# fp32 transformer layer: self-attention, memory attention, gated feed-forward

A Trainium2 kernel in Tile, and a series of changes to it. Each change is traced through the code, then its result is given.

The fp32 operands of the large products are split by `split` into a high part and a remainder in float32r, and TensorE forms each such product from three matmuls into PSUM. Attention, the memory attention and the feed-forward follow one another; the feed-forward works on 2 x 2 blocks with the seven products of `PRODUCTS`, whose partial sums share PSUM tiles by role, and the gate-up results go through `f_d` in HBM to the down blocks. Weights stream through the three-slot tags `ws`, `wh` and `wl`, while tagged pools in SBUF hold activations, scores and small statistics. TensorE and the SP queue keep program order through `manual_schedule`; other ready work may move, ordered by tracked reads and writes and by the release of tile slots. Residuals, layer norms and the gating run on VectorE, ScalarE and GpSimd.

## The inputs

The reference program's inputs, by name, type and shape:

~~~text
x: float32 [1, 512, 2048]
mem: float32 [1, 256, 2048]
w_in: float32 [1, 2048, 4608]
sinks: float32 [1, 16]
g_swa: float32 [1, 1024]
g_sb: float32 [1, 1024]
w_o: float32 [1, 2048, 2048]
ln1_g: float32 [1, 2048]
ln1_b: float32 [1, 2048]
w_q_mem: float32 [1, 2048, 2048]
w_kv_mem: float32 [1, 2048, 4096]
w_o_mem: float32 [1, 2048, 2048]
ln2_g: float32 [1, 2048]
ln2_b: float32 [1, 2048]
w_gate_up: float32 [1, 2048, 11264]
w_down: float32 [1, 5632, 2048]
ln3_g: float32 [1, 2048]
ln3_b: float32 [1, 2048]
~~~

## The kernel

This version passes the check below. Parts that the changes do not touch are left out, as marked.

~~~python
from contextlib import ExitStack
import numpy as np
import concourse.bass as bass
import concourse.tile as tile
from concourse import mybir
from concourse._compat import with_exitstack
F32 = mybir.dt.float32
F32R = mybir.dt.float32r
AF = mybir.ActivationFunctionType
ALU = mybir.AluOpType
AX = mybir.AxisListType
P = 128
S = 512
D = 2048
NCH = D // P
NT = S // P
M = 256
FF = 5632
NFT = FF // P
ALPHA = 2.0 ** 0.25
LN_EPS = 1e-5
RMS_EPS = 1e-6
MEM_SCALE = 512.0 ** -0.5
NB = FF // 512
DOWN = [8, 8, 6]
EARLY = 3
LOADS = 2
SIDE4 = 4
LAG = 2
SIDE = 2
SIDE2 = 2
SIDE3 = 2
AHEAD = 2
TURN = 2
def a_head(j, half):
    return 4 * (2 * (j // 4) + half) + j % 4
@with_exitstack
def layer(ctx, tc, io, out):
    nc = tc.nc
    ctx.enter_context(nc.allow_non_contiguous_dma(reason="layout"))
    ctx.enter_context(tc.manual_schedule(engines={mybir.EngineType.PE, mybir.EngineType.SP}))
    PS = bass.MemoryType.PSUM
    const = ctx.enter_context(tc.tile_pool(name="const", bufs=1))
    px = ctx.enter_context(tc.tile_pool(name="px", bufs=4))
    pm = ctx.enter_context(tc.tile_pool(name="pm", bufs=14))
    pt = ctx.enter_context(tc.tile_pool(name="pt", bufs=2))
    pg = ctx.enter_context(tc.tile_pool(name="pg", bufs=4))
    pw = ctx.enter_context(tc.tile_pool(name="pw", bufs=3))
    sm = ctx.enter_context(tc.tile_pool(name="sm", bufs=2))
    banks = ctx.enter_context(ExitStack())
    def open_banks(k):
        banks.close()
        return banks.enter_context(tc.tile_pool(name=f"ps{k}", bufs=1, space=PS, reuse_waits="tile"))
    ps = open_banks(0)
    dram = ctx.enter_context(tc.tile_pool(name="dram", bufs=1, space=bass.MemoryType.DRAM))
    def xtile(half, shape, name, dt=F32R):
        return px.tile(shape, dt, tag=f"x{half}", name=name)
    def mtile(shape, name, dt=F32R):
        return pm.tile(shape, dt, tag="m", name=name)
    def ttile(role, shape, name, dt=F32):
        return pt.tile(shape, dt, tag=f"t{role}", name=name)
    def gtile(shape, name, dt=F32):
        return pg.tile(shape, dt, tag="g", name=name)
    def otile(name, dt=F32):
        return sm.tile([P, 512], dt, tag="o", name=name, bufs=4)
    def f32(ap):
        return ap.bitcast(F32)
    def ps_z(name):
        return ps.tile([P, 2, 512], F32, tag="z", name=name, bufs=2)
    def ps_lin(name):
        return ps.tile([P, 512], F32, tag="lin", name=name, bufs=2)
    def ps_tr(name):
        return ps.tile([P, 512], F32, tag="tr", name=name)
    def ps_av(name):
        return ps.tile([P, 512], F32, tag="av", name=name)
    def four_banks(i, name):
        if i % 2 == 0:
            a, b = ps_z(f"{name}a"), ps_z(f"{name}b")
            return [a[:, 0], b[:, 0], a[:, 1], b[:, 1]]
        return [ps_lin(f"{name}a"), ps_lin(f"{name}b"), ps_tr(f"{name}c"), ps_av(f"{name}d")]
    def split(hi, lo, src):
        nc.scalar.copy(hi, src)
        return nc.vector.tensor_tensor(lo, src, f32(hi), op=ALU.subtract)
    def urgent(f, *args, **kw):
        with tc.high_priority():
            f(*args, **kw)
    def stage(src, name):
        st = pw.tile([P, 1024], F32, tag="ws", name=f"{name}s")
        nc.sync.dma_start(st, src)
        return st
    def unit(src, name):
        st = stage(src, name)
        hi = pw.tile([P, 1024], F32R, tag="wh", name=f"{name}h")
        lo = pw.tile([P, 1024], F32R, tag="wl", name=f"{name}l")
        latest[0] = split(hi, lo, st).ins
        return hi, lo
    latest = [None]
    def mm3(acc, lhs, rhs, first, last):
        lh, ll = lhs
        rh, rl = rhs
        nc.tensor.matmul(acc, lh, rh, start=first, stop=False)
        nc.tensor.matmul(acc, lh, rl, start=False, stop=False)
        nc.tensor.matmul(acc, ll, rh, start=False, stop=last)
    def both(operands):
        heads = [operands(h, cs(h, 64)) for h in range(2)]
        for i, j in ((0, 0), (0, 1), (1, 0)):
            for acc, lhs, rhs in heads:
                nc.tensor.matmul(acc, lhs[i], rhs[j], start=(i, j) == (0, 0), stop=i == 1)
    def at(pair, *idx):
        return pair[0][idx], pair[1][idx]
    ALL = slice(None)
    def cs(i, w):
        return slice(i * w, (i + 1) * w)
    nc.scalar.preload_act_table_set("natural_log_exp_and_others")
    ident = const.tile([P, P], F32, name="ident")
    dmt = const.tile([P, 2, 256], F32, name="dmt")
    bd = const.tile([P, P], F32R, name="bd")
    nsink = const.tile([P, 16], F32, name="nsink")
    gq = const.tile([P, 16], F32, name="gq")
    ones = const.tile([P, 1], F32, name="ones")
    nc.gpsimd.memset(ones, 1.0)
    def load_consts():
        bdf = otile("bdf")[:, :P]
        snk = otile("snk")[:, :16]
        nc.sync.dma_start(ident, io["ident"])
        nc.sync.dma_start(dmt, io["dmt"])
        nc.sync.dma_start(bdf, io["bd"])
        nc.vector.tensor_copy(bd, bdf)
        nc.sync.dma_start(snk, io["sinks"].partition_broadcast(P))
        nc.vector.tensor_scalar_mul(nsink, snk, -1.0)
        nc.sync.dma_start(gq, io["g_mix"])
    xh = [xtile(i // 2, [P, 4, 512], f"xh{i}") for i in range(4)]
    xl = [xtile(i // 2, [P, 4, 512], f"xl{i}") for i in range(4)]
    def xc(c):
        return xh[c // 4][:, c % 4], xl[c // 4][:, c % 4]
    vb = [(mtile([P, 1024], f"vbh{t}"), mtile([P, 1024], f"vbl{t}")) for t in range(NT)]
    va = (mtile([P, NT, 256], "vah"), mtile([P, NT, 256], "val"))
    for nb in range(2):
        acc = four_banks(nb, f"v{nb}")
        for u in range(8):
            if nb == 0 and u == 0:
                st, ws = pw.tile([P, 2, 512], F32, tag="ws", name="x0s"), pw.tile([P, 1024], F32, tag="ws", name="wvb0s")
                w = pw.tile([P, 1024], F32R, tag="wh", name="wvb0h"), pw.tile([P, 1024], F32R, tag="wl", name="wvb0l")
# ... lines 144 to 190 left out
    def load_mem():
        mh = [xtile(0, [P, 8, M], f"mh{i}") for i in range(2)]
        ml = [xtile(0, [P, 8, M], f"ml{i}") for i in range(2)]
        for u in range(4):
            st = stage(io["memT"][u], f"mem{u}").rearrange("p (c n) -> p c n", c=4)
            sl = slice((u % 2) * 4, (u % 2) * 4 + 4)
            split(mh[u // 2][:, sl], ml[u // 2][:, sl], st)
        mem["c"] = lambda c: (mh[c // 8][:, c % 8], ml[c // 8][:, c % 8])
    def mem_project(src, name, dst):
        mc = mem["c"]
        for o in range(16):
# ... lines 202 to 210 left out
    def mem_values():
        load_mem()
        th = [xtile(1, [P, 8, M], f"mvh{i}") for i in range(2)]
        tl = [xtile(1, [P, 8, M], f"mvl{i}") for i in range(2)]
        mem["v"] = lambda c: (th[c // 8][:, c % 8], tl[c // 8][:, c % 8])
        yield from mem_project(io["w_mv"], "mv", mem["v"])
    mix_d = dram.tile([8, P, 1024], F32, name="mix_d")
    class Head:
        def __init__(self, i):
            self.i = i
            self.o = None
# ... lines 222 to 249 left out
    class Stick:
        def __init__(self, p, n, head, avs):
            self.p, self.n, self.head, self.avs = p, n, head, avs
            self.needs = [("kb", p), ("qb", p)]
# ... lines 254 to 279 left out
        def parts(self):
            p, n = self.p, self.n
            def turn(kk):
                if kk == 0:
                    self.pth = ttile(2, [P, 1024], f"pbh{p}_{n}", F32R)
                    self.ptl = ttile(3, [P, 1024], f"pbl{p}_{n}", F32R)
                nn = min(2, n + 1 - kk)
                tr = ps_tr(f"trb{p}_{n}_{kk}")
                for i in range(nn):
                    for h in range(2):
                        nc.tensor.transpose(tr[:, cs(2 * i + h, P)], self.a[:, h, cs(kk + i, P)], ident)
                sl = slice(kk * 256, (kk + nn) * 256)
                urgent(split, self.pth[:, sl], self.ptl[:, sl], tr[:, :nn * 256])
            def values(kk):
                if kk == 0 and n % 2 == 0:
                    self.avs[n // 2] = ps_av(f"avb{p}_{n}")
                av = self.avs[n // 2]
                for kt in range(kk, min(kk + 2, n + 1)):
                    sl = slice(kt * 256, kt * 256 + 256)
                    mm3(av[:, cs(n % 2, 256)], at(vb[kt], ALL, cs(p, P)), (self.pth[:, sl], self.ptl[:, sl]),
                        kt == 0, kt == n)
                if n % 2 == 1 and kk + 2 >= n:
                    urgent(self.head.take, av, n // 2)
            kks = range(0, n + 1, 2)
            return [lambda kk=kk: turn(kk) for kk in kks] + [lambda kk=kk: values(kk) for kk in kks]
    class Window:
        def __init__(self, j, st, head):
            self.j, self.st, self.head = j, st, head
            self.needs = [("ka", j // 4), ("qa", j)]
        def scores(self):
# ... lines 310 to 312 left out
            for b in range(2):
                n = 2 * st + b
                keys = slice(max(n - 1, 0) * P, max(n - 1, 0) * P + 256)
                both(lambda h, r: (z[:, h, cs(b, 256)], at(q, r, cs(n, P)), at(k, r, keys)))
            s = mtile([P, 2, 512], f"sa{j}_{st}", F32)
            s4 = s.rearrange("p h (b n) -> p (h b) n", b=2)
            for h in range(2):
                dist = dmt if st == 0 else dmt[:, 1:2].to_broadcast([P, 2, 256])
                slope = 2.0 ** (-8.0 * (a_head(j, h) + 1) / 16)
                nc.vector.scalar_tensor_tensor(
                    s[:, h].rearrange("p (b n) -> p b n", b=2), dist, -float(np.float32(slope)),
                    z[:, h].rearrange("p (b n) -> p b n", b=2), op0=ALU.mult, op1=ALU.add)
            mx = sm.tile([P, 4], F32, tag="mx", name=f"mx{j}_{st}")
            nm = sm.tile([P, 4], F32, tag="nm", name=f"nm{j}_{st}")
            rs = sm.tile([P, 4], F32, tag="rs", name=f"rs{j}_{st}")
            mx2 = mx.rearrange("p (h b) -> p h b", b=2)
            nm2 = nm.rearrange("p (h b) -> p h b", b=2)
            nc.vector.tensor_reduce(mx, s4, axis=AX.X, op=ALU.max)
            nsk = nsink[:, 2 * j:2 * j + 2].unsqueeze(2).to_broadcast([P, 2, 2])
            nc.vector.scalar_tensor_tensor(nm2, mx2, -1.0, nsk, op0=ALU.mult, op1=ALU.min)
            for i in range(4):
                nc.scalar.activation(s4[:, i], s4[:, i], AF.Exp, bias=nm[:, i:i + 1], accum_out=rs[:, i:i + 1])
            nc.vector.tensor_tensor(mx2, nm2, nsk, op=ALU.subtract)
            nc.scalar.activation(mx, mx, AF.Exp)
            nc.vector.tensor_tensor(rs, rs, mx, op=ALU.add)
            nc.vector.reciprocal(rs, rs)
            nc.vector.tensor_tensor(s4, s4, rs.unsqueeze(2).to_broadcast([P, 4, 256]), op=ALU.mult)
            self.s = s
        def parts(self):
            j, st = self.j, self.st
            def kts(b):
                n = 2 * st + b
                return [0] if n == 0 else [n - 1, n]
            def turn(b):
                s = self.s
                if b == 0:
                    self.pth = ttile(2, [P, 1024], f"pah{j}_{st}", F32R)
                    self.ptl = ttile(3, [P, 1024], f"pal{j}_{st}", F32R)
                tr = ps_tr(f"tra{j}_{st}_{b}")
                for i in range(len(kts(b))):
                    for h in range(2):
                        nc.tensor.transpose(tr[:, cs(2 * i + h, P)], s[:, h, b * 256 + i * P:b * 256 + (i + 1) * P], ident)
                w = len(kts(b)) * 256
                urgent(split, self.pth[:, b * 512:b * 512 + w], self.ptl[:, b * 512:b * 512 + w], tr[:, :w])
# ... lines 357 to 367 left out
    class Filler:
        def __init__(self):
            self.todo = []
            self.done = 0
        def add(self, gen):
            self.todo.append(gen)
        def run(self, n):
            while n > 0 and self.todo:
                try:
                    next(self.todo[0])
                    n -= 1
                    self.done += 1
                except StopIteration:
                    self.todo.pop(0)
        def until(self, key):
            while key not in proj:
                self.run(1)
        def drain(self):
            while self.todo:
                self.run(1)
# ... lines 388 to 429 left out
    def kt(c):
        return kth[c // 4][:, c % 4], ktl[c // 4][:, c % 4]
# ... lines 432 to 434 left out
    def load_mix(u):
        st = stage(mix_d[u], f"mix{u}").rearrange("p (c n) -> p c n", c=2)
        split(mixh[u], mixl[u], st)
# ... lines 438 to 441 left out
    vo_d = dram.tile([4, 4, P, 1024], F32, name="vo_d")
# ... lines 443 to 463 left out
    def steps(name, src, groups, partial, first_half_early):
        a, b = {}, {}
        def load(tiles, make, blk, g):
            def f():
                tiles[g] = make(g)
                nc.sync.dma_start(tiles[g], src(blk, g))
            return f
        def a_tile(g):
            return gtile([P, 1024], f"{name}a{g}")
        def b_tile(g):
            return ttile(2 + g % 2, [P, 1024], f"{name}b{g}")
        def st_tile(g):
            return pw.tile([P, 1024], F32, tag="ws", name=f"{name}s{g}")
        def hilo(src_):
            hi = pw.tile([P, 1024], F32R, tag="wh", name=f"{name}h")
            lo = pw.tile([P, 1024], F32R, tag="wl", name=f"{name}l")
            latest[0] = split(hi, lo, src_).ins
            return hi, lo
        def add(dst, x):
            nc.vector.tensor_tensor(dst, dst, x, op=ALU.add)
        def summed(dst, x, g):
            def f():
                add(dst[g], x[g])
                return hilo(dst[g])
            return f
        def plain(x, g, then=None):
            def f():
                w = hilo(x[g])
                if then:
                    add(then[g], x[g])
                return w
            return f
# ... lines 496 to 523 left out
    def weights():
        queue = []
        def make():
            return queue.pop(0)()
        for product in block_products:
# ... lines 529 to 536 left out
    def gate_up(n):
        return lambda b, g: io["w_gu"][n, b, g]
    def down(n, g0):
        return lambda b, g: io["w_dn"][n, b, g0 + g]
# ... lines 541 to 543 left out
    block_products = [(f"gu{n}", gate_up(n), 4, n < EARLY, False) for n in gu_order] + [
        (f"dn{i}_{n}", down(n, starts[i] // 2), DOWN[i] // 2, False, (i, n) == (len(DOWN) - 1, 1)) for i in range(len(DOWN)) for n in range(2)]
    def all_weights():
        for n in coming():
            yield unit(*n)
        yield from weights()
    source = all_weights()
    ahead = []
    def next_unit():
        while len(ahead) <= AHEAD:
            w = next(source, None)
            if w is None:
                break
            ahead.append(w)
        return ahead.pop(0)
    x0 = [xtile(0, [P, 2, 1024], f"x0_{t}", F32) for t in range(NT)]
    y = [[x0[t][:, i] for i in range(2)] for t in range(NT)]
    def ycol(t, nb):
        return y[t][nb // 2][:, cs(nb % 2, 512)]
    def residual(t, nb, acc):
        urgent(nc.vector.scalar_tensor_tensor, ycol(t, nb), ycol(t, nb), ALPHA, acc, op0=ALU.mult, op1=ALU.add)
    stats = {}
    def bn(name, t, nb):
        if (name, t) not in stats:
            stats[name, t] = sm.tile([P, 4, 6], F32, tag="bst", name=f"{name}st{t}", bufs=4)
        nc.vector.bn_stats(stats[name, t][:, nb], ycol(t, nb))
    for nb in range(4):
        acc = four_banks(nb, f"wo{nb}")
        for u in range(8):
            w = next_unit()
            for c in range(2):
                for t in range(NT):
                    k = 2 * u + c
                    lhs = (mixh[u][:, c, cs(t, P)], mixl[u][:, c, cs(t, P)])
                    mm3(acc[t], lhs, at(w, ALL, cs(c, 512)), k == 0, k == 15)
            if nb == 0:
                nc.sync.dma_start(y[u % 4][u // 4], io["x_nat"][u % 4, u // 4])
        for t in range(NT):
            residual(t, nb, acc[t])
            bn("n1", t, nb)
    def load_gb(gname, bname, tile_of=gtile):
        g = [tile_of([P, 1024], f"{gname}{i}", F32) for i in range(2)]
        b = [tile_of([P, 1024], f"{bname}{i}", F32) for i in range(2)]
        for i in range(2):
            nc.sync.dma_start(g[i], io[gname][cs(i, 1024)].partition_broadcast(P))
            nc.sync.dma_start(b[i], io[bname][cs(i, 1024)].partition_broadcast(P))
        return g, b
    def measure(name, ts, nbs):
        for t in ts:
            for nb in nbs:
                bn(name, t, nb)
            yield
    def layer_norm(t, name, gb, shared=(), to=None):
        yield from normalise(t, *moments(t, name), gb, shared, to)
        if to:
            y[t] = to
    def moments(t, name):
        mv = sm.tile([P, 4], F32, tag="mv", name=f"{name}mv{t}", bufs=4)
        nc.vector.bn_aggr(mv[:, 0:2], stats[name, t])
        mu, v, r0, r1 = (mv[:, i:i + 1] for i in range(4))
        nc.vector.tensor_scalar_add(v, v, LN_EPS)
        nc.scalar.activation(r0, v, AF.Ln)
        nc.scalar.activation(r0, r0, AF.Exp, scale=-0.5)
        nc.vector.scalar_tensor_tensor(r1, r0, v, r0, op0=ALU.mult, op1=ALU.mult)
        nc.vector.tensor_scalar(r1, r1, -0.5, 1.5, op0=ALU.mult, op1=ALU.add)
        nc.vector.tensor_tensor(r0, r0, r1, op=ALU.mult)
        return mu, r0
    def normalise(t, mu, r0, gb, shared, to):
        g, b = gb
        if shared:
            neg = sm.tile([P, 4], F32, tag="nm", name=f"neg{t}")[:, :1]
            nc.gpsimd.tensor_scalar_mul(neg, mu, -1.0)
        for nb in range(4):
            yc = ycol(t, nb)
            yn = to[nb // 2][:, cs(nb % 2, 512)] if to else yc
            gc, bc = g[nb // 2][:, cs(nb % 2, 512)], b[nb // 2][:, cs(nb % 2, 512)]
            if nb in shared:
                nc.scalar.activation(yn, yc, AF.Identity, bias=neg)
                nc.gpsimd.tensor_tensor(yn, yn, gc, op=ALU.mult)
                nc.scalar.mul(yn, yn, r0)
                nc.gpsimd.tensor_tensor(yn, yn, bc, op=ALU.add)
                continue
            nc.vector.scalar_tensor_tensor(yn, yc, mu, gc, op0=ALU.subtract, op1=ALU.mult)
            yield
            nc.vector.scalar_tensor_tensor(yn, yn, r0, bc, op0=ALU.mult, op1=ALU.add)
            yield
    def transposed(name):
        hh, hl = {}, {}
        def put(t, nb, bank):
            if nb not in hh:
                hh[nb] = xtile(nb // 2, [P, 4, 512], f"{name}h{nb}")
                hl[nb] = xtile(nb // 2, [P, 4, 512], f"{name}l{nb}")
            tr = bank(f"{name}tr{t}_{nb}")
            for c in range(4):
                o = (nb % 2) * 512 + c * P
                nc.tensor.transpose(tr[:, cs(c, P)], y[t][nb // 2][:, o:o + P], ident)
            urgent(split, hh[nb][:, :, cs(t, P)], hl[nb][:, :, cs(t, P)], tr.rearrange("p (c n) -> p c n", c=4))
            yield
        return put, lambda c: (hh[c // 4][:, c % 4], hl[c // 4][:, c % 4])
    def ps_z1(name):
        return ps_z(name)[:, 0]
    spare = [ps_tr, ps_av, ps_lin, ps_lin]
    def free_bank(name):
        spare.append(spare.pop(0))
        return spare[-1](name)
    class Side(Filler):
        def run(self, n):
            if self.todo:
                with tc.issue_after(latest[0]):
                    super().run(n)
# ... lines 654 to 676 left out
    for nb in range(2, 4):
        for t in range(NT):
            side.add(put(t, nb, free_bank))
    pth, ptl = {}, {}
    def keys(hp, i2):
        name = f"kq{hp}_{i2}"
        banks = (ps_lin, ps_lin), (ps_tr, ps_av)
        acc = [bank(f"{name}_{i}") for i, bank in enumerate(banks[i2 % 2])]
        spare[:] = banks[1 - i2 % 2]
        kh, kl = mtile([P, 2, 512], f"{name}h"), mtile([P, 2, 512], f"{name}l")
        for hh in range(2):
            w = next_unit()
            for i in range(2):
                for c in range(4):
                    o = c * 256 + i * P
                    mm3(acc[i][:, cs(hh, M)], at(w, ALL, slice(o, o + P)), kt(4 * (2 * hp + hh) + c), c == 0, c == 3)
            if hp == 0 and hh == 0:
                side.run(1)
        for i in range(2):
            urgent(split, kh[:, i], kl[:, i], acc[i])
        return kh, kl
    def soft(hp, t, sc):
        sc = sc.rearrange("p (h m) -> p h m", h=2)
        pr = otile(f"pr{hp}_{t}").rearrange("p (h m) -> p h m", h=2)
        nm = sm.tile([P, 2], F32, tag="nm", name=f"mnm{hp}_{t}")
        rs = sm.tile([P, 2], F32, tag="rs", name=f"mrs{hp}_{t}")
        nc.vector.tensor_reduce(nm, sc, axis=AX.X, op=ALU.max)
        nc.vector.tensor_scalar_mul(nm, nm, -MEM_SCALE)
        for i in range(2):
            nc.scalar.activation(pr[:, i], sc[:, i], AF.Exp, bias=nm[:, i:i + 1], scale=MEM_SCALE,
                                 accum_out=rs[:, i:i + 1])
        nc.vector.reciprocal(rs, rs)
        nc.vector.tensor_tensor(pr, pr, rs.unsqueeze(2).to_broadcast([P, 2, M]), op=ALU.mult)
        def turn(tr):
            for i in range(2):
                for m in range(2):
                    nc.tensor.transpose(tr[:, cs(2 * i + m, P)], pr[:, i, cs(m, P)], ident)
            for i in range(2):
                h = 2 * hp + i
                if h not in pth:
                    pth[h], ptl[h] = mtile([P, 2, 512], f"pmh{h}"), mtile([P, 2, 512], f"pml{h}")
                urgent(split, pth[h][:, :, cs(t, P)], ptl[h][:, :, cs(t, P)],
                       tr[:, cs(i, 256)].rearrange("p (m n) -> p m n", m=2))
        return turn
    turns = []
    def scores(acc, i2, kq, ts):
        for t in ts:
            for c in range(2):
                k = 2 * i2 + c
                mm3(acc[t], at(hc(k), ALL, cs(t, P)), at(kq, ALL, c), k == 0, k == 15)
# ... lines 727 to 743 left out
    def pmem(h, c, t):
        return pth[h][:, c, cs(t, P)], ptl[h][:, c, cs(t, P)]
    gb2 = load_gb("ln2_g", "ln2_b")
    y_d = dram.tile([2, 2, P, 4, 512], F32, name="y_d")
    early_d = dram.tile([EARLY, 2, P, 2, 512], F32, name="early_d")
    f_d = dram.tile([len(DOWN), 7, 2, P, 2048], F32, name="f_d")
    raw = {}
    blocks = {}
    def put(t, nb, bank):
        key = (t // 2, nb // 2)
        if key not in raw:
            raw[key] = xtile(1, [P, 8, 256], f"hr{key[0]}{key[1]}", F32)
        tr = bank(f"h2tr{t}_{nb}")
        for c in range(4):
            o = (nb % 2) * 512 + c * P
            nc.tensor.transpose(tr[:, cs(c, P)], y[t][nb // 2][:, o:o + P], ident)
        c0 = (nb % 2) * 4
        urgent(nc.scalar.copy, raw[key][:, c0:c0 + 4, cs(t % 2, P)], tr.rearrange("p (c n) -> p c n", c=4))
        yield
    def block(name, tile_of):
        hi, lo = tile_of(name + "h"), tile_of(name + "l")
        blocks[name] = hi, lo
        return hi, lo
    def x_halves(half):
        def of(name):
            w = xtile(half, [P, 8, 256], name)
            return [w[:, 0:4], w[:, 4:8]]
        return of
    def m_halves(name):
        return [mtile([P, 4, 256], f"{name}{j}") for j in range(2)]
    def split_block(name, src, hi, lo):
        for j in range(2):
            split(hi[j], lo[j], src[:, cs(j, 4)])
            yield
    def first_half(kh):
        name = ("a11", "a12")[kh]
        hi, lo = block(name, x_halves(0))
        yield from split_block(name, raw[0, kh], hi, lo)
    def combine(dst, f):
        for j in range(2):
            f(*(r[:, cs(j, 4)] for r in dst))
            yield
    def minus(out_, x, z):
        nc.vector.scalar_tensor_tensor(out_, x, -1.0, z, op0=ALU.mult, op1=ALU.subtract)
    def less(out_, x, z):
        nc.vector.tensor_tensor(out_, x, z, op=ALU.subtract)
    def second_half():
# ... lines 791 to 801 left out
    def a_block(name, c):
        hi, lo = blocks[name]
        return hi[c // 4][:, c % 4], lo[c // 4][:, c % 4]
    def keep(t):
        for i in range(2):
            nc.gpsimd.dma_start(y_d[:, i].rearrange("n p t c -> p n t c")[:, :, t],
                                y[t][i].rearrange("p (n c) -> p n c", n=2))
        yield
# ... lines 810 to 845 left out
    side.add(second_half())
    def product(acc, name, g, w, first, last, ts=(0, 1)):
        for c in range(2):
            ah, al = a_block(name, 2 * g + c)
            wh, wl = at(w, ALL, cs(c, 512))
            for t in ts:
                for i, (l, r) in enumerate(((ah, wh), (ah, wl), (al, wh))):
                    nc.tensor.matmul(acc[:, t], l[:, cs(t, P)], r, start=first and c == 0 and i == 0,
                                     stop=last and c == 1 and i == 2, skip_group_check=True)
    def product_turned(acc, name, g, w, first, last):
        z = acc.rearrange("p b (h n) -> p (b h) n", h=2)
        for c in range(2):
            ah, al = a_block(name, 2 * g + c)
            wh, wl = at(w, ALL, cs(c, 512))
            for j in range(4):
                for i, (l, r) in enumerate(((wh, ah), (wh, al), (wl, ah))):
                    nc.tensor.matmul(z[:, j], l[:, cs(j, P)], r, start=first and c == 0 and i == 0 and j % 2 == 0,
                                     stop=last and c == 1 and i == 2, skip_group_check=True)
# ... lines 864 to 880 left out
    PRODUCTS = [("a11", 0), ("s1", 1), ("s2", 0), ("s4", 1), ("s3", 0), ("a12", 2), ("a22", 0)]
    F_BLOCKS = {"a11": 0, "a12": 1, "a22": 2, "s1": 3, "s2": 4, "s3": 5, "s4": 6}
    tt, stt = nc.vector.tensor_tensor, nc.vector.scalar_tensor_tensor
    hooks = {}
    def at_step(block_, place, f):
        block_, place = block_ + int(place // 7), place % 7
        hooks.setdefault((block_, int(place), int(place % 1 * block_products[block_][2])), []).append(f)
    def quad(name):
        return ttile(0, [P, 2, 512], name)
    class GateUp:
        def __init__(self, i, n):
            self.i, self.n, self.partial = i, n, n < EARLY
        def begin(self):
            if self.partial:
                self.e1 = quad(f"e1_{self.n}")
                nc.sync.dma_start(self.e1, early_d[self.n, 0])
                def load():
                    self.cl = [otile(f"cl{self.n}_{t}") for t in range(2)]
                    for t in range(2):
                        nc.gpsimd.dma_start(self.cl[t], early_d[self.n, 1][:, t])
                at_step(self.i, 2.75, load)
        def end(self, place, acc):
            n = self.n
            if place == 0:
                self.e1 = quad(f"e1_{n}")
                urgent(nc.scalar.copy, self.e1, acc)
            elif place == 1:
                self.e5 = quad(f"e5_{n}")
                urgent(nc.scalar.copy, self.e5, acc)
            elif place == 2:
                self.f = xtile(1, [P, 4, 512], f"f{n}", F32)
                self.u2, self.u3 = self.f[:, 0:2], self.f[:, 2:4]
                if self.partial:
                    urgent(tt, self.u2, self.e1, acc, op=ALU.add)
                else:
                    urgent(nc.scalar.copy, self.u2, acc)
            elif place == 3:
                urgent(tt, self.u2, self.u2, acc, op=ALU.add)
                if self.partial:
                    for t in range(2):
                        nc.scalar.activation(self.cl[t], self.cl[t], AF.Silu)
                        stt(self.u2[:, t], self.u2[:, t], -1.0, self.cl[t], op0=ALU.mult, op1=ALU.mult)
            elif place == 4:
                if self.partial:
                    urgent(tt, self.e1, self.e1, acc, op=ALU.add)
                    tt(self.u3, self.e1, self.e5, op=ALU.add)
                else:
                    urgent(nc.scalar.copy, self.u3, acc)
                    tt(self.u3, self.u3, self.e5, op=ALU.add)
            elif place == 5:
                urgent(tt, self.e1, self.e1, acc, op=ALU.add)
                nc.scalar.activation(self.e1, self.e1, AF.Silu)
                stt(self.u2, self.u2, -1.0, self.e1, op0=ALU.mult, op1=ALU.mult)
            elif place == 6:
                if self.partial:
                    urgent(tt, self.e1, self.e1, acc, op=ALU.add)
                    acc = self.e1
                urgent(nc.scalar.activation, self.e5, acc, AF.Silu)
                urgent(stt, self.u3, self.u3, -1.0, self.e5, op0=ALU.mult, op1=ALU.mult)
                following = block_kinds[self.i + 1]
                start, step = (1.25, 0.35) if following.partial else (0.5, 0.35)
                for k, f in enumerate(self.pieces()):
                    at_step(self.i + 1, start + step * k, f)
        def pieces(self):
            chunk, slot = divmod(2 * self.n, 8)
            blocks_ = self.f.rearrange("p (h x) (k n) -> p h x k n", h=2, k=2)
            a11, a12, a21, a22 = (blocks_[:, h, :, k] for h in range(2) for k in range(2))
            def piece(name, src_, make=None):
                def f():
                    with tc.issue_after(latest[0]):
                        if make:
                            make()
                        hi, lo = otile(f"fh{name}{self.n}", F32R), otile(f"fl{name}{self.n}", F32R)
                        split(*(v.rearrange("p (x n) -> p x n", x=2) for v in (hi, lo)), src_)
                    for k, v in enumerate((hi, lo)):
                        nc.gpsimd.dma_start(f_d[chunk, F_BLOCKS[name], k][:, slot * 256:slot * 256 + 512], f32(v))
                return f
            return [piece("a11", a11), piece("a12", a12), piece("a22", a22),
                    piece("s1", a22, lambda: less(a22, a22, a21)),
                    piece("s3", a21, lambda: less(a21, a11, a21)),
                    piece("s2", a11, lambda: minus(a11, a22, a11)),
                    piece("s4", a12, lambda: minus(a12, a12, a11))]
    class Down:
        partial = False
        def __init__(self, i, chunk, n):
            self.i, self.chunk, self.n = i, chunk, n
            self.last = chunk == len(DOWN) - 1
        def begin(self):
            self.y11 = load_q(self, 0, 0, quad)
            def rest():
                u = xtile(1, [P, 4, 512], f"yu{self.i}", F32)
                nc.gpsimd.dma_start(u, y_d[self.n, 1])
                self.y12, self.y22 = u[:, 0:2], u[:, 2:4]
                if self.e5 is not None:
                    self.update(self.y22, self.e5, True, ALU.subtract)
            def last_quad():
                self.y21 = load_q(self, 0, 1, quad)
            self.e5 = None
            if self.i == len(gu_order):
                at_step(self.i, 2.85, rest)
                at_step(self.i, 4, last_quad)
            else:
                last_quad()
                rest()
        def update(self, y_, acc, first, op):
            if first and self.chunk == 0:
                urgent(stt, y_, y_, ALPHA, acc, op0=ALU.mult, op1=op)
            else:
                urgent(tt, y_, y_, acc, op=op)
        def end(self, place, acc):
            if place == 0:
                self.update(self.y11, acc, True, ALU.add)
            elif place == 1 and self.i == len(gu_order):
                self.e5 = quad("e5")
                urgent(nc.scalar.copy, self.e5, acc)
            elif place == 1:
                self.update(self.y22, acc, True, ALU.subtract)
            elif place == 2:
                self.update(self.y12, acc, True, ALU.subtract)
            elif place == 3:
                self.update(self.y12, acc, False, ALU.subtract)
                self.done(self.y12, 1, 0)
            elif place == 4:
                self.update(self.y22, acc, False, ALU.subtract)
                self.done(self.y22, 1, 1)
            elif place == 5:
                self.update(self.y11, acc, False, ALU.add)
                self.done(self.y11, 0, 0)
            elif place == 6:
                for t in range(2) if self.last else (slice(0, 2),):
                    self.update(self.y21[:, t], acc[:, t], True, ALU.add)
                self.done(self.y21, 0, 1)
        def done(self, y_, nh, th):
            if not self.last:
                nc.gpsimd.dma_start(y_d[self.n, nh][:, cs(th, 2)], y_)
                return
            for t in range(2):
                final[2 * th + t, 2 * nh + self.n] = y_[:, t]
                urgent(bn, "n3", 2 * th + t, 2 * nh + self.n)
    final = {}
    def load_q(self, nh, th, tile_of):
        q = tile_of(f"yq{self.i}_{nh}{th}")
        nc.gpsimd.dma_start(q, y_d[self.n, nh][:, cs(th, 2)])
        return q
    class Last(Down):
        def begin(self):
            self.e5 = None
        def fetch(self):
            def m(name):
                return mtile([P, 2, 512], name, F32)
            def t3(name):
                return ttile(3, [P, 2, 512], name)
            self.y11, self.y21 = load_q(self, 0, 0, m), load_q(self, 0, 1, m)
            self.y12, self.y22 = load_q(self, 1, 0, m), load_q(self, 1, 1, t3)
    def ycol(t, nb):
        return final[t, nb]
    def normalised(t, shared=()):
        yield from layer_norm(t, "n3", hold["gb"], shared)
        for nb in range(4):
            nc.sync.dma_start(out[cs(t, P), cs(nb, 512)], ycol(t, nb))
# ... lines 1041 to 1045 left out
    last = block_kinds[-1]
    def f_blocks(chunk, before):
        size = DOWN[chunk] * 256
        def get(tiles, name, k):
            at0 = 0
            for ft, o, w in tiles:
                for o2 in range(0, w, 1024):
                    w2 = min(1024, w - o2)
                    nc.sync.dma_start(f32(ft)[:, o + o2:o + o2 + w2], f_d[chunk, F_BLOCKS[name], k][:, at0:at0 + w2])
                    at0 += w2
# ... lines 1056 to 1067 left out
        def rows(state, k, c):
            o = c * 256
            for ft, o0, w in state[k]:
                if o < w:
                    return ft[:, o0 + o:o0 + o + 256]
                o -= w
        for j, (name, _) in enumerate(PRODUCTS):
            state = {}
            for k in range(2):
                at_step(before, 2 + 1.5 * j + 0.75 * k, lambda name=name, k=k, state=state: fetch(name, k, state))
            down_blocks[chunk, name] = lambda c, state=state: (rows(state, 0, c), rows(state, 1, c))
    down_blocks = {}
    hold = {}
    def a_block(name, c):
        if hold["chunk"] is None:
            hi, lo = blocks[name]
            return hi[c // 4][:, c % 4], lo[c // 4][:, c % 4]
        return down_blocks[hold["chunk"], name](c)
    for i, kind in enumerate(block_kinds):
        hold["chunk"] = getattr(kind, "chunk", None)
        chunk = 0 if hold["chunk"] is None else hold["chunk"] + 1
        following = block_kinds[i + 1] if i + 1 < len(block_kinds) else None
        if following and getattr(following, "chunk", None) != hold["chunk"]:
            f_blocks(chunk, i)
        groups = block_products[i][2]
        if kind is last:
            def load_last_gb():
                hold["gb"] = load_gb("ln3_g", "ln3_b", mtile)
            at_step(i, 3.7, load_last_gb)
        elif following is last:
            at_step(i, 4.4, last.fetch)
        kind.begin()
        acc, begun = {}, set()
        order = [0, 1, 5, 2, 3, 4, 6] if kind is last else [1, 2, 3, 4, 6] if kind.partial else range(7)
        for place in order:
            name, role = PRODUCTS[place]
            if kind.partial and place == 6:
                role = 2
            if role not in acc:
                acc[role] = ps.tile([P, 2, 512], F32, tag=f"z{(i + role) % 3}", name=f"zz{i}_{role}")
            z = acc[role]
            fresh = role not in begun
            begun.add(role)
            if kind is last and place == 6:
                ws = [next_unit() for _ in range(groups)]
                for t in range(2):
                    for g in range(groups):
                        product(z, name, g, ws[g], False, g == groups - 1, (t,))
                        side.run(SIDE4)
            else:
                for g in range(groups):
                    for f in hooks.pop((i, place, g), ()):
                        f()
                    (product if isinstance(kind, Down) else product_turned)(
                        z, name, g, next_unit(), fresh and g == 0, g == groups - 1)
                    side.run(SIDE4)
            kind.end(place, z)
            if kind is last and place == 2:
                tc.keep_in_program_order(nc.scalar.preload_act_table_set("natural_log_exp_and_others"))
            if kind is last and place == 3:
                for t in range(2):
                    side.add(normalised(t))
    assert not hooks
    side.drain()
    for t in range(2, NT):
        for _ in normalised(t, {2: (2, 3), 3: (3,)}[t]):
            pass
def _tiles_ws(w):
    k, n = w.shape
    return np.ascontiguousarray(w.reshape(k // 1024, 8, P, n // P, P).transpose(3, 0, 2, 1, 4)).reshape(
        n // P, k // 1024, P, 1024)
def _tiles_as(w):
    k, n = w.shape
    return np.ascontiguousarray(w.reshape(k // 256, 2, P, n // 512, 512).transpose(3, 0, 2, 1, 4)).reshape(
        n // 512, k // 256, P, 1024)
def _arrange(inp):
    a = {k: np.asarray(v) for k, v in inp.items()}
    x, mem = a["x"][0], a["mem"][0]
    w_in = a["w_in"][0]
    order = [a_head(j, half) for j in range(8) for half in range(2)]
    rows = np.concatenate([np.arange(h * 64, h * 64 + 64) for h in order])
    r = {}
    r["xT"] = np.ascontiguousarray(x.T.reshape(8, 2, P, S).transpose(0, 2, 1, 3)).reshape(8, P, 1024)
    r["x_nat"] = np.ascontiguousarray(x.reshape(NT, P, 2, 1024).transpose(0, 2, 1, 3))
    r["memT"] = np.ascontiguousarray(mem.T.reshape(4, 4, P, M).transpose(0, 2, 1, 3)).reshape(4, P, 1024)
    r["w_qa"] = _tiles_ws(w_in[:, :1024][:, rows])
# ... lines 1154 to 1188 left out
def kernel(**inputs):
# ... lines 1190 to 1193 left out
    io = {k: nc.dram_tensor(f"in_{k}", v.shape, mybir.dt.from_np(v.dtype), kind="ExternalInput").ap()
          for k, v in arrays.items()}
    out = nc.dram_tensor("out_0", (S, D), F32, kind="ExternalOutput").ap()
# ... lines 1197 to 1201 left out
~~~

## The check

Each version is built for the chip and then run in the instruction-level simulator with its race detector on. The run must end, and the outputs must be finite and agree with the reference within bounds. A version can fail by a data race (a PSUM bank conflict among them), a semaphore race, a deadlock, NaN or inf, wrong values, a read of memory that it has not written, or a refusal by the build. The simulator fills memory that was never written with NaN and refuses most reads of bytes that still belong to an earlier tile. Tile gives a tile its slot at its first write; tiles of one tag take their slots in the order in which the code first writes them, while other ready work may be reordered; a deadlock over slots is found when the kernel is built.

## Change 1, to the kernel above

~~~diff
--- before.py
+++ after.py
@@ -42,9 +42,11 @@
     PS = bass.MemoryType.PSUM
     const = ctx.enter_context(tc.tile_pool(name="const", bufs=1))
     px = ctx.enter_context(tc.tile_pool(name="px", bufs=4))
+    sa = ctx.enter_context(tc.tile_pool(name="sa", bufs=2))
     pm = ctx.enter_context(tc.tile_pool(name="pm", bufs=14))
     pt = ctx.enter_context(tc.tile_pool(name="pt", bufs=2))
     pg = ctx.enter_context(tc.tile_pool(name="pg", bufs=4))
+    sb = ctx.enter_context(tc.tile_pool(name="sb", bufs=2))
     pw = ctx.enter_context(tc.tile_pool(name="pw", bufs=3))
     sm = ctx.enter_context(tc.tile_pool(name="sm", bufs=2))
     banks = ctx.enter_context(ExitStack())
@@ -63,6 +65,9 @@
         return pg.tile(shape, dt, tag="g", name=name)
     def otile(name, dt=F32):
         return sm.tile([P, 512], dt, tag="o", name=name, bufs=4)
+    homes = {"mv": sa, "mx": sa, "nm": sa, "rs": sb}
+    def small(shape, tag, name, bufs=2):
+        return homes.get(tag, sm).tile(shape, F32, tag=tag, name=name, bufs=bufs)
     def f32(ap):
         return ap.bitcast(F32)
     def ps_z(name):
@@ -117,7 +122,7 @@
     bd = const.tile([P, P], F32R, name="bd")
     nsink = const.tile([P, 16], F32, name="nsink")
     gq = const.tile([P, 16], F32, name="gq")
-    ones = const.tile([P, 1], F32, name="ones")
+    ones = sm.tile([P, 1], F32, tag="ones", name="ones", bufs=1)
     nc.gpsimd.memset(ones, 1.0)
     def load_consts():
         bdf = otile("bdf")[:, :P]
@@ -322,9 +327,9 @@
                 nc.vector.scalar_tensor_tensor(
                     s[:, h].rearrange("p (b n) -> p b n", b=2), dist, -float(np.float32(slope)),
                     z[:, h].rearrange("p (b n) -> p b n", b=2), op0=ALU.mult, op1=ALU.add)
-            mx = sm.tile([P, 4], F32, tag="mx", name=f"mx{j}_{st}")
-            nm = sm.tile([P, 4], F32, tag="nm", name=f"nm{j}_{st}")
-            rs = sm.tile([P, 4], F32, tag="rs", name=f"rs{j}_{st}")
+            mx = small([P, 4], "mx", f"mx{j}_{st}")
+            nm = small([P, 4], "nm", f"nm{j}_{st}")
+            rs = small([P, 4], "rs", f"rs{j}_{st}")
             mx2 = mx.rearrange("p (h b) -> p h b", b=2)
             nm2 = nm.rearrange("p (h b) -> p h b", b=2)
             nc.vector.tensor_reduce(mx, s4, axis=AX.X, op=ALU.max)
@@ -598,7 +603,7 @@
         if to:
             y[t] = to
     def moments(t, name):
-        mv = sm.tile([P, 4], F32, tag="mv", name=f"{name}mv{t}", bufs=4)
+        mv = small([P, 4], "mv", f"{name}mv{t}", bufs=4)
         nc.vector.bn_aggr(mv[:, 0:2], stats[name, t])
         mu, v, r0, r1 = (mv[:, i:i + 1] for i in range(4))
         nc.vector.tensor_scalar_add(v, v, LN_EPS)
@@ -611,7 +616,7 @@
     def normalise(t, mu, r0, gb, shared, to):
         g, b = gb
         if shared:
-            neg = sm.tile([P, 4], F32, tag="nm", name=f"neg{t}")[:, :1]
+            neg = small([P, 4], "nm", f"neg{t}")[:, :1]
             nc.gpsimd.tensor_scalar_mul(neg, mu, -1.0)
         for nb in range(4):
             yc = ycol(t, nb)
@@ -698,8 +703,8 @@
     def soft(hp, t, sc):
         sc = sc.rearrange("p (h m) -> p h m", h=2)
         pr = otile(f"pr{hp}_{t}").rearrange("p (h m) -> p h m", h=2)
-        nm = sm.tile([P, 2], F32, tag="nm", name=f"mnm{hp}_{t}")
-        rs = sm.tile([P, 2], F32, tag="rs", name=f"mrs{hp}_{t}")
+        nm = small([P, 2], "nm", f"mnm{hp}_{t}")
+        rs = small([P, 2], "rs", f"mrs{hp}_{t}")
         nc.vector.tensor_reduce(nm, sc, axis=AX.X, op=ALU.max)
         nc.vector.tensor_scalar_mul(nm, nm, -MEM_SCALE)
         for i in range(2):
~~~

The change moves the mv, mx and nm tiles from sm to a new pool sa and rs to a new pool sb, through a helper small, and moves ones from const to sm. Two things are to be checked: whether ones keeps its single slot in sm until its last read, and whether each moved tag keeps enough slots for its live tiles with all pools fitting in SBUF.

`ones` is one tile of the tag `ones` with `bufs=1`, made by a straight-line statement that runs once. `nc.gpsimd.memset(ones, 1.0)` is its first write and takes the slot, and the slot's release depends on every access of the tile. `o` and `bst` are other tags of sm with slots of their own, so their tiles cannot land there before the last read or after it.

`small` looks the tag up in `homes` and passes `bufs` on: 2 for mx, nm and rs, equal to the pools' `bufs=2`, and 4 from `moments`. Slots count per tag, so each moved tag has as many as it had. `Window.scores`, `normalise` and `soft` all take nm through `small`, so they share the two nm slots of sa.

A small tile is padded to 32 bytes per partition. sa takes 128 + 64 + 64 = 256 and sb 64, which are the 320 that sm gives up; `ones` moves 32 from const to sm. The sum is that of the kernel, which fits.

Verdict: it passes the check.

Result: the version passed the check.

## Change 2, to the kernel above

~~~diff
--- before.py
+++ after.py
@@ -1098,11 +1098,9 @@
             at_step(i, 4.4, last.fetch)
         kind.begin()
         acc, begun = {}, set()
-        order = [0, 1, 5, 2, 3, 4, 6] if kind is last else [1, 2, 3, 4, 6] if kind.partial else range(7)
-        for place in order:
-            name, role = PRODUCTS[place]
-            if kind.partial and place == 6:
-                role = 2
+        for place, (name, role) in enumerate(PRODUCTS):
+            if kind.partial and place in (0, 5):
+                continue
             if role not in acc:
                 acc[role] = ps.tile([P, 2, 512], F32, tag=f"z{(i + role) % 3}", name=f"zz{i}_{role}")
             z = acc[role]
@@ -1113,25 +1111,26 @@
                 for t in range(2):
                     for g in range(groups):
                         product(z, name, g, ws[g], False, g == groups - 1, (t,))
-                        side.run(SIDE4)
             else:
                 for g in range(groups):
                     for f in hooks.pop((i, place, g), ()):
                         f()
-                    (product if isinstance(kind, Down) else product_turned)(
-                        z, name, g, next_unit(), fresh and g == 0, g == groups - 1)
-                    side.run(SIDE4)
+                    product(z, name, g, next_unit(), fresh and g == 0, g == groups - 1)
             kind.end(place, z)
-            if kind is last and place == 2:
+            if kind is last and place == 4:
                 tc.keep_in_program_order(nc.scalar.preload_act_table_set("natural_log_exp_and_others"))
-            if kind is last and place == 3:
+            if kind is last and place == 5:
                 for t in range(2):
-                    side.add(normalised(t))
+                    for _ in layer_norm(t, "n3", hold["gb"]):
+                        pass
+                    for nb in range(4):
+                        nc.sync.dma_start(out[cs(t, P), cs(nb, 512)], ycol(t, nb))
     assert not hooks
-    side.drain()
     for t in range(2, NT):
-        for _ in normalised(t, {2: (2, 3), 3: (3,)}[t]):
+        for _ in layer_norm(t, "n3", hold["gb"], {2: (2, 3), 3: (3,)}[t]):
             pass
+        for nb in range(4):
+            nc.sync.dma_start(out[cs(t, P), cs(nb, 512)], ycol(t, nb))
 def _tiles_ws(w):
     k, n = w.shape
     return np.ascontiguousarray(w.reshape(k // 1024, 8, P, n // P, P).transpose(3, 0, 2, 1, 4)).reshape(
~~~

The change runs all products through product in plain PRODUCTS order, drops the partial blocks' role switch at place 6, and replaces side-queued final work with inline layer_norm and stores. Two things are to be checked: whether z at place 6 of a partial block holds only what GateUp.end must add to e1, and whether product leaves z in the layout that pieces() and f_d need.

`PRODUCTS` gives s2, s3 and a22 role 0. A partial block skips places 0 and 5, so `acc[0]` is begun at place 2, continued at place 4 and met again at place 6 with `fresh` False. There a22's product adds onto s2 + s3. `GateUp.end` has added s2 + s3 to `e1` at place 4 and adds the whole PSUM tile at place 6, so `e1` counts s2 + s3 twice.

The Trainium skill's TensorE page states that a matmul computes `lhsT.T @ rhs`. `product` makes the activations `l[:, cs(t, P)]` stationary, so tokens lie on the partitions and 512 columns along the row. `product_turned` makes the weights stationary, with columns on the partitions and 256 tokens along the row. Both fill [P, 2, 512], so no shape objects.

`pieces()` writes `self.f` to `f_d` unturned, and a `Down` product contracts those partitions with the rows of `w_dn`: tokens now meet feed-forward channels. This fault comes first, from the first product of every gate-up block; the double count enters only at place 6 of partial blocks. The output values are wrong.

Verdict: it gives wrong values.

Result: the version gave wrong values.

~~~text
output 0 (1, 512, 2048): relative error 1.150e+00 (under 2e-2 is asked for); farthest at (0, 494, 1647): -11.524604797363281 for 7.2682037353515625
~~~

## Change 3, to the kernel above

~~~diff
--- before.py
+++ after.py
@@ -937,50 +937,58 @@
                     acc = self.e1
                 urgent(nc.scalar.activation, self.e5, acc, AF.Silu)
                 urgent(stt, self.u3, self.u3, -1.0, self.e5, op0=ALU.mult, op1=ALU.mult)
-                following = block_kinds[self.i + 1]
-                start, step = (1.25, 0.35) if following.partial else (0.5, 0.35)
-                for k, f in enumerate(self.pieces()):
-                    at_step(self.i + 1, start + step * k, f)
-        def pieces(self):
-            chunk, slot = divmod(2 * self.n, 8)
-            blocks_ = self.f.rearrange("p (h x) (k n) -> p h x k n", h=2, k=2)
-            a11, a12, a21, a22 = (blocks_[:, h, :, k] for h in range(2) for k in range(2))
-            def piece(name, src_, make=None):
-                def f():
-                    with tc.issue_after(latest[0]):
-                        if make:
-                            make()
-                        hi, lo = otile(f"fh{name}{self.n}", F32R), otile(f"fl{name}{self.n}", F32R)
-                        split(*(v.rearrange("p (x n) -> p x n", x=2) for v in (hi, lo)), src_)
-                    for k, v in enumerate((hi, lo)):
-                        nc.gpsimd.dma_start(f_d[chunk, F_BLOCKS[name], k][:, slot * 256:slot * 256 + 512], f32(v))
-                return f
-            return [piece("a11", a11), piece("a12", a12), piece("a22", a22),
-                    piece("s1", a22, lambda: less(a22, a22, a21)),
-                    piece("s3", a21, lambda: less(a21, a11, a21)),
-                    piece("s2", a11, lambda: minus(a11, a22, a11)),
-                    piece("s4", a12, lambda: minus(a12, a12, a11))]
+                for j, place in ((0, 0.5), (1, 1.25)):
+                    at_step(self.i + 1, place + (block_kinds[self.i + 1].partial and place == 0.5),
+                            lambda j=j: self.turn(j))
+        def chained(self, dst, acc):
+            if self.partial:
+                urgent(tt, dst, self.e1, acc, op=ALU.add)
+            else:
+                urgent(nc.scalar.copy, dst, acc)
+        def turn(self, j):
+            pr = 2 * self.n + j
+            bank = [ps.tile([P, 512], F32, tag=f"tr{k}", name=f"ftr{k}_{pr}") for k in range(2)]
+            for k in range(2):
+                for t in range(NT):
+                    o = (2 * j + k) * P
+                    nc.tensor.transpose(bank[k][:, cs(t, P)], self.f[:, t, o:o + P], ident)
+            x1 = otile(f"fx{pr}")
+            urgent(nc.scalar.copy, x1, bank[0])
+            a11, a21 = (x1[:, cs(h, 256)] for h in range(2))
+            a12, a22 = (bank[1][:, cs(h, 256)] for h in range(2))
+            chunk, slot = divmod(pr, 8)
+            def pieces(tile_):
+                return tile_.rearrange("p (b n) -> p b n", b=2)
+            def keep_blocks(b, hi, lo):
+                for k, v in enumerate((hi, lo)):
+                    nc.gpsimd.dma_start(f_d[chunk, b:b + 2, k].rearrange("b p n -> p b n")[:, :, cs(slot, 256)],
+                                        f32(pieces(v)))
+            s12, s34 = otile(f"fs12_{pr}"), otile(f"fs34_{pr}")
+            less(s12[:, 0:256], a22, a21)
+            minus(s12[:, 256:512], s12[:, 0:256], a11)
+            less(s34[:, 0:256], a11, a21)
+            minus(s34[:, 256:512], a12, s12[:, 256:512])
+            first = otile(f"fa{pr}", F32R)
+            split(first[:, 0:256], first[:, 256:512], a11)
+            nc.gpsimd.dma_start(f_d[chunk, 0].rearrange("k p n -> p k n")[:, :, cs(slot, 256)], f32(pieces(first)))
+            for b, src_ in ((1, bank[1]), (3, s12), (5, s34)):
+                hi, lo = otile(f"fh{b}_{pr}", F32R), otile(f"fl{b}_{pr}", F32R)
+                split(hi, lo, src_)
+                keep_blocks(b, hi, lo)
     class Down:
         partial = False
         def __init__(self, i, chunk, n):
             self.i, self.chunk, self.n = i, chunk, n
             self.last = chunk == len(DOWN) - 1
         def begin(self):
-            self.y11 = load_q(self, 0, 0, quad)
+            self.y11, self.y21 = load_q(self, 0, 0, quad), load_q(self, 0, 1, quad)
             def rest():
                 u = xtile(1, [P, 4, 512], f"yu{self.i}", F32)
                 nc.gpsimd.dma_start(u, y_d[self.n, 1])
                 self.y12, self.y22 = u[:, 0:2], u[:, 2:4]
-                if self.e5 is not None:
-                    self.update(self.y22, self.e5, True, ALU.subtract)
-            def last_quad():
-                self.y21 = load_q(self, 0, 1, quad)
-            self.e5 = None
-            if self.i == len(gu_order):
-                at_step(self.i, 2.85, rest)
-                at_step(self.i, 4, last_quad)
+            if self.chunk == 0 and self.n == 0:
+                at_step(self.i, 1.5, rest)
             else:
-                last_quad()
                 rest()
         def update(self, y_, acc, first, op):
             if first and self.chunk == 0:
~~~

The change replaces GateUp.pieces with a turn that transposes self.f through PSUM before writing f_d, and simplifies the loads in Down.begin. Two things are to be checked: whether self.f, as product_turned fills it, has the orientation that turn's transposes expect, and whether the first Down block has a quad slot for e5 beside y11 and y21 and still folds e5 into y22.

A gate-up block still calls `product_turned`, so `self.f` has feed-forward columns on the partitions and tokens along the row. `turn` transposes `self.f[:, t, o:o + P]` for `t in range(NT)` as if tokens were on the partitions. Those values would be wrong, but slots are settled when the kernel is built, before any value exists.

`quad` is tag `t0` of pt, with `bufs=2`. In the first Down block `begin` loads y11 and y21 into both slots. At place 1 `end` still runs `self.e5 = quad("e5")`, a third tile. y11 is freed after its update and store at place 5, y21 after place 6.

The copy into e5 reads role 1's PSUM tile. At place 3 the s4 product accumulates into that tile, so it waits for the copy. TensorE is under `manual_schedule`, so place 5's matmuls stand behind place 3's. e5 waits for y11 or y21, they for places 5 and 6, those for place 3, and place 3 for e5: the circle is closed. `rest` also no longer takes e5 from y22, a fault of values that the build never reaches.

Verdict: it deadlocks.

Result: the version deadlocked.

~~~text
DeadlockException: Deadlock detected!
Tile yu12_22529 (needed by I-22530, InstDMACopy from kernel.py::987) is waiting for a slot of tag 'x1' of pool 'px' (bufs=4); all of that tag's slots are held by s2l0_21736, s4h0_21830, s4l0_21920, yu11_22105.
Tile e5_22145 (needed by I-22146, InstTensorCopy from kernel.py::86) is waiting for a slot of tag 't0' of pool 'pt' (bufs=2); all of that tag's slots are held by yq11_00_21895, yq11_01_21897.
Tile dn0_0h_22240 (needed by I-22242, InstTensorCopy from kernel.py::82) is waiting for a slot of tag 'wh' of pool 'pw' (bufs=3); all of that tag's slots are held by dn0_0h_22184, dn0_0h_22200, dn0_0h_22219.
[cut]
~~~
